# A change to a kernel

A Trainium2 kernel in raw Bass. Each change is traced through the code before it is run; then its result is given, and at the end why.

## The inputs

From the reference program:

~~~python
D_MODEL = 1024
BATCH = 1
SEQ = 512
DEPTH = 1
D_MIX = 2 * D_MODEL
D_CONV = D_MIX // 2
D_LRU = D_MIX - D_CONV
CONV_GROUPS = 8
LRU_HEADS = 8
LRU_HEAD_DIM = D_LRU // LRU_HEADS
CONV_KERNEL = 31
SHORT_CONV = 4
LRU_C = 8.0
D_IN = 3 * D_CONV + 2 * D_LRU
EPS = 1e-6
N_META = 16
GRID_W = 64
Q_BLOCK = 128
ROPE_THETA = 10000.0
MLA_HEADS = 4
Q_LORA = 256
KV_LORA = 128
NOPE_DIM = 128
ROPE_DIM = 64
V_DIM = 128
QK_DIM = NOPE_DIM + ROPE_DIM
GQA_HEADS = 4
GQA_KV_HEADS = 2
GQA_DIM = 128
AXIAL_HALF = GQA_DIM // 2
MLA_WIDTH = MLA_HEADS * V_DIM
GQA_WIDTH = GQA_HEADS * GQA_DIM
MIX_WIDTH = MLA_WIDTH + GQA_WIDTH
IN_SPLITS = (Q_LORA, KV_LORA, ROPE_DIM, GQA_HEADS * GQA_DIM, GQA_KV_HEADS * GQA_DIM, GQA_KV_HEADS * GQA_DIM)
IN_COLS = sum(IN_SPLITS)
IN_OFFSETS = tuple(int(o) for o in np.cumsum(IN_SPLITS)[:-1])
N_EXPERTS = 32
TOP_K = 4
D_FF = D_MODEL
SWIGLU_LIMIT = 7.0
SWIGLU_ALPHA = 1.702
RMS_EPS = 1e-6
LN_EPS = 1e-5
DEEPNORM_ALPHA = (2.0 * DEPTH) ** 0.25
def setup_inputs(seed=0):
    out = dict(first_inputs(seed))
    for name, value in second_inputs(seed + 1).items():
        if name != "x":
            out[name + "_2"] = value
    return out
def setup_inputs(seed=0):
    import zlib
    import numpy as np
    out = dict(_drawn_inputs(seed))
    spreads = {}
    factors = {'dw_b': 4.444,
     'cln_b': 6.888,
     'pw2_b': 3.803,
     'br': 8.0,
     'bi': 4.67,
     'g_q_a_2': 4.67,
     'g_q_gqa_2': 5.606,
     'g_k_gqa_2': 5.089,
     'b_router_2': 3.538,
     'b_gate_up_2': 8.0,
     'b_down_2': 6.41,
     'ln2_b_2': 2.853}
    for name, (base, spread) in spreads.items():
        noise = np.random.default_rng([zlib.crc32(name.encode()), seed]).standard_normal(out[name].shape)
        drawn = base * np.exp(spread * noise) if base else spread * noise
        out[name] = __import__('jax').numpy.asarray(drawn.astype(out[name].dtype))
    for name, factor in factors.items():
        out[name] = (out[name] * factor).astype(out[name].dtype)
    return out
~~~

## The kernel

This version passes the check below. Parts that the changes do not touch are left out, as marked.

~~~python
from contextlib import ExitStack
import math
import concourse.bass as bass
from concourse import mybir
F32 = mybir.dt.float32
F32R = mybir.dt.float32r
I32 = mybir.dt.int32
U32 = mybir.dt.uint32
ALU = mybir.AluOpType
ACT = mybir.ActivationFunctionType
AX = mybir.AxisListType
P = 128
D = 1024
KD = D // P
T = 512
TC = T // P
META = 16
L = T + META
LC = TC + 1
# ... lines 20 to 24 left out
E = 32
TOPK = 4
HM = 4
NOPE, ROPE = 128, 64
LIMIT = 7.0
SWALPHA = 1.702
# ... lines 31 to 47 left out
ROWS = {"gate_b": 0, "final_g": 1024, "ln_emb_g": 2048, "ln_emb_b": 3072, "ln1_g": 4096, "ln1_b": 5120, "g_qk": 6144,
        "b_router": 6400, "ln2_g": 6432, "ln2_b": 7456}
NROWS = 8480
RING1 = 3
TILE = 2048
N_MOD, N_IN, N_GATE, N_PW2, N_OUT, N_IN2, N_Q, N_KV, N_O = 8, 20, 4, 4, 8, 6, 1, 1, 4
# ... lines 54 to 61 left out
N_PHASE1 = T_O + N_O
EXPERT_TILES = 12
# ... lines 64 to 70 stand in the diff
    def go(self, ins):
        self.n += 1
        ins.then_inc(self.sem, 1)
    def wait(self):
        self.eng.wait_ge(self.sem, self.n)
    def link(self, ins):
        self.go(ins)
        self.wait()
def program(nc, a, out, h1_dram, y_dram):
    with ExitStack() as ctx:
        sems = {}
        def sig(name):
            if name not in sems:
                sems[name] = ctx.enter_context(nc.semaphore(name))
            return sems[name]
        def sb(name, shape, dt=F32):
            return ctx.enter_context(nc.sbuf_tensor(name, shape, dt))
        ps = ctx.enter_context(nc.psum_tensor("ps", [P, 8, 512], F32))
        ring = sb("ring", [P, RING1, TILE])
        chan = sb("chan", [P, NCHAN])
        const = sb("const", [P, NCONST])
        qk_rows = sb("qk_rows", [P, 2 * P + E])
# ... lines 93 to 103 stand in the diff
        def cst(name, lo=0, hi=None, p=P):
            o, n = CONST[name]
            return const[0:p, o + lo:o + (n if hi is None else hi)]
        class Area:
            def __init__(self, at=0):
                self.at = at
# ... lines 110 to 120 left out
        hT = m1.take(KD, T)
# ... lines 122 to 128 left out
        lru = m1.take(4, T)
# ... lines 130 to 136 stand in the diff
        x2 = Area(0).take(TC, D)
# ... lines 138 to 172 left out
        xe = m3.take(D)
        ysb = m3.take(D)
        actv = m3.take(D)
        glu = m3.take(2, T)
        gsig = m3.take(2, T)
        oh = m3.take(TC, P)
        posm = m3.take(TC, E)
        assert m3.at <= AT_H - KD * E
        ext = Area(after_h).take(SLOTS - RING1, TILE)
        m3 = Area(after_h + (SLOTS - RING1) * TILE)
        ln_rows = m3.take(2, D)
# ... lines 184 to 200 left out
        cur = m3.take(TC)
        dcur = m3.take(TC, 2)
        ybuf = [ext[:, q // 2, (q % 2) * D:(q % 2 + 1) * D] for q in range(TC)]
        bgu_raw = m3.take(2 * D)
        cols = {}
        used = [0]
        def col(name, n=None):
            if name not in cols:
                cols[name] = (used[0], n)
                used[0] += n
                assert used[0] <= 512
            o, n = cols[name]
            return small[:, o:o + n]
        c_act, c_sig, lam_abs, lam_e, lam_neg = (col(n, 8) for n in ("c_act", "c_sig", "lam_abs", "lam_e", "lam_neg"))
        rate, nrate, lam_z, shift, gain = (col(n, 8) for n in ("rate", "nrate", "lam_z", "shift", "gain"))
# ... lines 216 to 221 left out
        o_ss, o_ln, o_rstd = (col(n, 2 * TC) for n in ("o_ss", "o_ln", "o_rstd"))
        ln_var, ln_ln, ln_rstd = (col(n, TC) for n in ("ln_var", "ln_ln", "ln_rstd"))
# ... lines 224 to 229 stand in the diff
        gate_s = sb("gate_s", [P, 1])
        idx_s = sb("idx_s", [P, 1], I32)
# ... lines 232 to 236 left out
        ONE = cst("one")
        IDENT = cst("ident")
        tile_ready = [sig(f"tile{s}_ready") for s in range(SLOTS)]
        def wait_tile(eng, n):
            eng.wait_ge(tile_ready[n % RING1], 16 * (n // RING1 + 1))
        def tile(n):
            return ring[:, n % RING1, :]
# ... lines 244 to 261 left out
        Z_UNITS = [(g, t) for g in range(3) for t in range(LC) if (g, t) != (1, TC)]
# ... lines 263 to 282 stand in the diff
            eng.wait_ge(sig("list_ready"), 2)
        block = ctx.enter_context(nc.Block())
# ... lines 285 to 290 stand in the diff
                    sp.wait_ge(*last_use(n - RING1))
                sp.dma_start(dst, src).then_inc(tile_ready[n % RING1], 16)
# ... lines 293 to 306 left out
            for n in range(N_IN2):
                g, kk = n // 2, n % 2
                lo, w = ((0, 448), (448, 512), (960, 512))[g]
# ... lines 310 to 317 left out
            def expert_tile(j, e):
# ... lines 319 to 324 left out
                sp.dma_start(x.rearrange("p (k n) -> p k n", k=2), src.rearrange("o (k p) n -> p (o k) n", p=P)).then_inc(tile_ready[j % SLOTS], 16)
            for j in range(EXPERT_TILES):
                if j < RING1:
                    sp.wait_ge(*last_use(max(n for n in range(N_PHASE1) if n % RING1 == j)))
# ... lines 329 to 336 stand in the diff
            with sp.Fori(1, n_items) as i:
# ... lines 338 to 347 stand in the diff
                sp.dma_start(ybuf[t], y_dram[t * P:(t + 1) * P, :]).then_inc(sig(f"y{t}_in"), 16)
            for t in range(TC - 1):
                sp.wait_ge(sig("out_ready"), t + 1)
                sp.dma_start(out[t * P:(t + 1) * P, :], ybuf[t]).then_inc(sig("out_written"), 16)
            for q in range(2):
                sp.wait_ge(sig("last_ready"), q + 1)
                sp.dma_start(out[T - P:T, q * 512:(q + 1) * 512], ybuf[TC - 1][:, q * 512:(q + 1) * 512]).then_inc(sig("out_written"), 16)
            sp.wait_ge(sig("out_written"), 16 * (TC + 1))
        @block.gpsimd
# ... lines 357 to 362 stand in the diff
            pool.wait_ge(sig("u_ready"), 2 * N_IN)
# ... lines 364 to 366 left out
            for t in range(LC):
                r = rows_of(t)
                pool.wait_ge(sig("h_scaled"), t + 1)
# ... lines 370 to 380 left out
            load_rows(ln_rows[:, 0, :], "ln1_g", D, sig("ln1_rows_in"))
# ... lines 382 to 387 stand in the diff
                if t == 0:
                    pool.wait_ge(sig("ln1_rows_in"), 32)
                nc.gpsimd.tensor_tensor(h1[:, t, :], h1[:, t, :], ln_rows[:, 1, :], ALU.add).then_inc(sig("h1_ready"), 1)
# ... lines 391 to 412 left out
            n_items = pool.value_load(nint[0:1, 0:1], min_val=E, max_val=E + 16)
# ... lines 414 to 433 stand in the diff
                nc.gpsimd.tensor_copy(dcur[:, :, 1:2], gmat[:, :, bass.ds(e, 1)])
                nc.gpsimd.tensor_tensor(cur.rearrange("p (t o) -> p t o", o=1), posm[:, :, bass.ds(e, 1)],
                                        tlist[:, bass.ds(m + 1, 1)].rearrange("p (t o) -> p t o", o=1).to_broadcast([P, TC, 1]),
                                        ALU.subtract).then_inc(sig("cur_ready"), 1)
# ... lines 438 to 448 stand in the diff
            def lru_gates(pe, j):
# ... lines 450 to 453 left out
                if j == 0:
                    pe.wait_ge(sig("gates_in"), 32)
# ... lines 456 to 461 left out
                    i = nc.tensor.matmul(ps[:, 4, :], cst("mean"), vc[:, k, :], start=(k == 0), stop=(k == KD - 1))
# ... lines 463 to 466 left out
                    nc.tensor.matmul(ps[:, 5, :], cst("mean"), rep[:, k % 2, :], start=(k == 0), stop=(k == KD - 1)).then_inc(sig("vsq_summed"), 1)
            def attention(pe):
                mm = nc.tensor.matmul
# ... lines 470 to 484 left out
                def turn(u):
                    if u >= 1:
                        pe.wait_ge(sig("probT"), 2 * u)
                    pe.wait_ge(sig("prob"), u + 1)
                    for c in range(TC):
                        i = nc.tensor.transpose(ps[:, 4, c * P:(c + 1) * P], pr[:, u % 2, c * P:(c + 1) * P], IDENT)
                    i = nc.tensor.transpose(ps[0:META, 5, 0:P], pr[:, u % 2, T:L], IDENT)
                    i.then_inc(sig("probT_ps"), 1)
# ... lines 493 to 518 left out
            def turn(x, bank):
                for k in range(4):
                    i = nc.tensor.transpose(ps[:, bank, k * P:(k + 1) * P], x[:, k * P:(k + 1) * P], IDENT)
                return i
            def experts(pe):
# ... lines 524 to 538 left out
                for c in range(TC):
                    i = nc.tensor.transpose(ps[0:E, 5, c * P:(c + 1) * P], gmat[:, c, :], IDENT)
# ... lines 541 to 547 stand in the diff
                    for q in range(2):
                        mm(ps[:, 4 + 2 * (c % 2) + q, :], gT[0:E, c * P:(c + 1) * P], bdown[0:E, q * 512:(q + 1) * 512],
                           start=True, stop=True).then_inc(sig("bdown_ps"), 1)
# ... lines 551 to 612 stand in the diff
                if n >= 2:
                    pe.wait_ge(sig("u_taken"), n - 1)
                w = tile(T_IN + n).rearrange("p (k n) -> p k n", k=KD)
                for half in range(2):
                    for k in range(KD):
                        if n == 0 and half == 0:
                            pe.wait_ge(sig("hT"), k + 1)
# ... lines 620 to 706 left out
                    i = nc.tensor.transpose(ps[:, 0, j * P:j * P + r], src, cst("ident", 0, r, r))
# ... lines 708 to 714 left out
                    i = nc.tensor.transpose(ps[:, bank, j * P:j * P + r], src[0:r, j * P:(j + 1) * P], cst("ident", 0, r, r))
# ... lines 716 to 809 left out
        @block.scalar
# ... lines 811 to 825 stand in the diff
            act.wait_ge(sig("xsq_summed"), KD)
# ... lines 827 to 836 stand in the diff
                act.wait_ge(sig("gates_ps"), j + 1)
                if j == 0:
                    act.wait_ge(sig("rate"), 1)
                if j >= 1:
                    act.wait_ge(sig("ylru"), j)
                A(r, ps[:, b, :], ACT.Sigmoid, bias=ch("br", j)).then_inc(sig("gates_taken"), 1)
# ... lines 843 to 960 left out
            def probs(u):
                hh, qt = UNITS[u]
                scale = (NOPE + ROPE) ** -0.5 if hh < HM else P ** -0.5
# ... lines 964 to 966 left out
                A(pr[:, u % 2, :], ps[:, 2 * (u % 2):2 * (u % 2) + 2, :].rearrange("p a b -> p (a b)")[:, 0:L], ACT.Exp,
                  bias=nmaxs[:, u:u + 1], scale=scale, accum_out=psums[:, u:u + 1]).then_inc(sig("prob"), 1)
# ... lines 969 to 993 left out
            for t in range(TC):
                act.wait_ge(sig("h1T_ps"), t + 1)
                for q in range(2):
                    A(h1T[:, 4 * q:4 * q + 4, t * P:(t + 1) * P], ps[:, 2 * (t % 2) + q, :].rearrange("p (k n) -> p k n", k=4), ACT.Copy).then_inc(sig("h1T"), 1)
            for t in range(TC):
                act.wait_ge(sig("best"), 1)
                A(gates[:, t, :], v8[:, t, 0:TOPK], ACT.Exp, bias=nv0[:, t:t + 1], accum_out=gsum[:, t:t + 1]).then_inc(sig("gate_exp"), 1)
# ... lines 1001 to 1018 stand in the diff
                def split_high(lo, hi):
                    for c in range(lo, hi):
# ... lines 1021 to 1031 stand in the diff
                sigmoid(0)
                split_high(12, 16)
                act.wait_ge(sig("at_ps"), i * 2 + 1)
# ... lines 1035 to 1049 stand in the diff
                act.wait_ge(sig("ln2_var"), t + 1)
                A(ln_ln[:, t:t + 1], bn_mv[:, t, 1:2], ACT.Ln, bias=cst("eps5")).then_inc(sig("ln2_log"), 1)
                act.wait_ge(sig("ln2_log"), t + 1)
                A(ln_rstd[:, t:t + 1], ln_ln[:, t:t + 1], ACT.Exp, scale=-0.5).then_inc(sig("ln2_rstd"), 1)
                act.wait_ge(sig("ln2_shift"), t + 1)
                act.wait_ge(sig("ln2_rstd"), t + 1)
                A(ybuf[t], ybuf[t], ACT.Identity, scale=ln_rstd[:, t:t + 1], bias=ln_shift[:, t:t + 1]).then_inc(sig("ln2_normed"), 1)
        @block.vector
        def _(dve):
            V = nc.vector
            st = Steps(dve, sig("dve_step"))
            dve.wait_ge(sig("c_sig"), 1)
# ... lines 1062 to 1090 stand in the diff
            st.link(V.tensor_tensor(gain, ps[:, 5, 8:16], ch("mod_b", 8, 8), ALU.add))
            st.link(V.scalar_tensor_tensor(gain, gain, 1.0, ch("norm_g", 0, 8), ALU.add, ALU.mult))
            for k in range(KD):
                V.tensor_scalar(hT[:, k, :], hT[:, k, :], gain[:, k:k + 1], shift[:, k:k + 1], ALU.mult, ALU.add).then_inc(sig("hT"), 1)
# ... lines 1095 to 1125 left out
            for n in range(N_IN):
# ... lines 1127 to 1132 left out
                elif n < 16:
# ... lines 1134 to 1140 left out
                    x_ = xs[:, j % 2, :]
# ... lines 1142 to 1215 left out
                V.tensor_tensor(h[0:r, t, :], h[0:r, t, :], rows1[0:r, 1, :], ALU.mult).then_inc(sig("h_scaled"), 1)
# ... lines 1217 to 1224 left out
            def z_sums(unit):
                g, t = Z_UNITS[unit]
                r = rows_of(t)
                z, n_, at = ((zA, 3, 0), (zB, 4, 3), (zC, 2, 7))[g]
# ... lines 1229 to 1263 left out
            def rotate_heads(unit):
                g, t = Z_UNITS[unit]
                r = rows_of(t)
                z, n_, at, col0, first = ((zB, 4, 0, 0, AT_B), (zC, 2, 4, P, AT_C))[g - 1]
# ... lines 1268 to 1308 left out
            def nmax(u):
                hh, qt = UNITS[u]
                scale = (NOPE + ROPE) ** -0.5 if hh < HM else P ** -0.5
# ... lines 1312 to 1339 left out
                V.tensor_tensor(h1[:, t, :], h1[:, t, :], ln_rows[:, 0, :], ALU.mult).then_inc(sig("h_scaled"), 1)
# ... lines 1341 to 1379 left out
            st.link(V.scalar_tensor_tensor(posm.rearrange("p t e -> p (t e)"), ps[:, 3, 0:TC * E], 1.0, routed.rearrange("p t e -> p (t e)"), ALU.add, ALU.mult))
            st.go(V.tensor_scalar(posm, posm, -1.0, None, ALU.add))
# ... lines 1382 to 1411 stand in the diff
            st.link(V.tensor_tensor(ftmp, feq, cst("over_e"), ALU.mult))
# ... lines 1413 to 1416 left out
            for q, x in enumerate((ev, tv)):
# ... lines 1418 to 1423 stand in the diff
            st.go(V.tensor_copy(elist[:, E:2 * E], ps[:, 3, 0:E]))
# ... lines 1425 to 1435 left out
            dve.wait_ge(sig("bgu_hi"), 1)
            V.tensor_tensor(bgu[E:2 * E, :], bgu_raw[E:2 * E, :], bgu[E:2 * E, :], ALU.subtract).then_inc(sig("bgu_lo"), 1)
            st.link(V.tensor_scalar(spare, cst("tok", TC - 1, TC), float(P), None, ALU.add))
            V.tensor_copy(idx_s[:], spare).then_inc(sig("idxs_ready"), 1)
            V.memset(gate_s[:], 0.0).then_inc(sig("idxs_ready"), 1)
# ... lines 1441 to 1497 stand in the diff
                for q in range(2):
                    st.go(V.bn_stats(bn_part[:, t, 6 * q:6 * q + 6], ybuf[t][:, q * 512:(q + 1) * 512]))
# ... lines 1500 to 1505 left out
            def last_gain(t):
                dve.wait_ge(sig("ln2_normed"), t + 1)
                V.tensor_tensor(ybuf[t], ybuf[t], ln_rows[:, 0, :], ALU.mult).then_inc(sig("h_scaled"), 1)
            last_stats(0)
            for t in range(TC):
                last_shift(t)
# ... lines 1512 to 1518 stand in the diff
def _chunks(v):
# ... lines 1520 to 1592 left out
~~~

## The check

Each version is built for the chip and then run in the instruction-level simulator with its race detector on. The run must end, and the outputs must be finite and agree with the reference within bounds. A version can fail by a data race, a semaphore race, a deadlock, NaN or inf, wrong values, a read of memory that it has not written, or a refusal by the build. The simulator fills memory that was never written with NaN and refuses most reads of bytes that still belong to an earlier tile.

## Change 1, to the kernel above

~~~diff
--- before.py
+++ after.py
@@ -64,7 +64,8 @@
 SLOTS = 6
 CHUNKS = 2 * EXPERT_TILES
 SPLITS = 4
-BY_POOL = (6, 13, 18)
+PAIRS = CHUNKS // 2
+LEAD = SPLITS // 2
 class Steps:
     def __init__(self, eng, sem):
         self.eng, self.sem, self.n = eng, sem, 0
@@ -93,11 +94,11 @@
         small = sb("small", [P, 512])
         ARENA = 29760
         arena = sb("arena", [P, ARENA])
-        split = sb("split", [P, SPLITS, 2, D], F32R)
+        split = sb("split", [P, 2, SPLITS, D], F32R)
         xTs = sb("xTs", [P, 2, KD, P], F32R)
         aTs = sb("aTs", [P, 2, KD, P], F32R)
-        bgu = sb("bgu", [2 * E, 2 * D], F32R)
-        eo = sb("eo", [2 * E, P], F32R)
+        bgu = sb("bgu", [P, 2 * D], F32R)
+        eo = sb("eo", [P, P], F32R)
         def ch(name, k=0, n=1):
             o = CHAN[name][0] + k
             return chan[:, o:o + n]
@@ -130,7 +131,7 @@
         gates_w = m1.take(2 * KD, P)
         crep = m1.take(KD, P)
         gate1 = m1.take(D)
-        mod_row = lru.rearrange("p a b -> p (a b)")
+        mod_acc = lru.rearrange("p a b -> p (a b)")
         rep = m1.take(2, T)
         rows1 = Area(m1.at - 2 * T - D - 3 * D).take(3, D)
         scs = Area(KD * T).take(KD, T)
@@ -224,6 +225,7 @@
         nv0, gsum = col("nv0", TC), col("gsum", TC)
         ev, tv = col("ev", 1), col("tv", 1)
         spare, ln_shift = col("spare", 1), col("ln_shift", TC)
+        top, sig_top, mark = col("top", 1), col("sig_top", 1), col("mark", 2)
         i8 = sb("i8", [P, TC, 8], U32)
         idx_g = sb("idx_g", [P, 1], I32)
         pair = sb("pair", [P, 2])
@@ -263,20 +265,17 @@
         AT_A, AT_B, AT_C, AT_QP = 0, LC, LC + TC, 2 * LC + TC
         UNITS = [(hh, qt) for hh in range(8) for qt in range(TC)]
         loads_before = [len([n for n in range(N_PHASE1) if n % RING1 == s_]) if s_ < RING1 else 0 for s_ in range(SLOTS)]
-        def low_ready(i, c):
-            if c in BY_POOL:
-                return sig("lo_pool"), i * len(BY_POOL) + (BY_POOL.index(c) + 1)
-            return sig("lo_ready"), i * (CHUNKS - len(BY_POOL)) + len([x for x in range(c + 1) if x not in BY_POOL])
-        def low_chunk(tt, i, c):
-            return tt(split[:, c % SPLITS, 1, :], chunk(c), split[:, c % SPLITS, 0, :], ALU.subtract).then_inc(low_ready(0, c)[0], 1)
         def both_rows(tt, e):
-            ident = cst("ident", 0, 2 * E, 2 * E)
-            return tt(eo[:], ident[:, bass.ds(e, 1)].to_broadcast([2 * E, P]), ident[:, bass.ds(e + E, 1)].to_broadcast([2 * E, P]),
+            ident = cst("ident")
+            return tt(eo[:], ident[:, bass.ds(e, 1)].to_broadcast([P, P]), ident[:, bass.ds(e + E, 1)].to_broadcast([P, P]),
                       ALU.add).then_inc(sig("eo_ready"), 1)
         def chunk(c):
             j = c // 2 % SLOTS
             x = ring[:, j, :] if j < RING1 else ext[:, j - RING1, :]
             return x[:, (c % 2) * D:(c % 2 + 1) * D]
+        def chunk_pair(p):
+            j = p % SLOTS
+            return ring[:, j, :] if j < RING1 else ext[:, j - RING1, :]
         def wait_alone(eng, sem, value):
             eng.wait_ge(sig("list_ready"), 1)
             eng.wait_ge(sem, value)
@@ -285,6 +284,8 @@
         @block.sync
         def _(sp):
             sp.dma_start(chan[:], a["chan"]).then_inc(sig("chan_in"), 16)
+            for k in range(KD):
+                sp.dma_start(hT[:, k, :], a["xT"][k * P:(k + 1) * P, :]).then_inc(sig("xT_in"), 16)
             sp.dma_start(const[:], a["const"]).then_inc(sig("const_in"), 16)
             def load(n, dst, src):
                 if n >= RING1:
@@ -329,8 +330,7 @@
                 elif j == RING1:
                     sp.wait_ge(sig("logits_ps"), 1)
                 elif j >= SLOTS:
-                    for c in (2 * (j - SLOTS), 2 * (j - SLOTS) + 1):
-                        sp.wait_ge(*low_ready(0, c))
+                    sp.wait_ge(sig("lo_ready"), LEAD + (j - SLOTS + 1))
                 expert_tile(j, 0)
             sp.wait_ge(sig("list_ready"), 3)
             n_items = sp.value_load(nint[0:1, 0:1], min_val=E, max_val=E + 16)
@@ -338,10 +338,7 @@
                 e = sp.value_load(eint[0:1, bass.ds(i, 1)], min_val=0, max_val=E - 1)
                 for j in range(EXPERT_TILES):
                     before = (i - 1) if j < SLOTS else i
-                    c = 2 * ((j - SLOTS) % EXPERT_TILES)
-                    for by_pool in sorted({c in BY_POOL, c + 1 in BY_POOL}):
-                        signal, count = low_ready(before, c + 1 if (c + 1 in BY_POOL) == by_pool else c)
-                        wait_alone(sp, signal, sp.to_reg(count))
+                    wait_alone(sp, sig("lo_ready"), sp.to_reg(before * PAIRS + (LEAD + (j - SLOTS) % EXPERT_TILES + 1)))
                     expert_tile(j, e)
             wait_alone(sp, sig("scattered"), n_items * 16 + 16)
             for t in range(TC):
@@ -357,6 +354,28 @@
         def _(pool):
             nc.gpsimd.memset(v[:, :, 0:TAPS - 1], 0.0).then_inc(sig("pads_zero"), 1)
             nc.gpsimd.memset(lxb[:, :, 0:STAPS - 1], 0.0).then_inc(sig("pads_zero"), 1)
+            pst = Steps(pool, sig("pool_step"))
+            G = nc.gpsimd
+            pool.wait_ge(sig("lam_ratio"), 1)
+            z_, zz, se = lam_z, rate, nrate
+            pst.link(G.tensor_tensor(zz, z_, z_, ALU.mult))
+            pst.link(G.memset(se, 1.0 / 21))
+            for q in range(19, 0, -2):
+                pst.link(G.tensor_tensor(se, se, zz, ALU.mult))
+                pst.link(G.tensor_scalar(se, se, 1.0 / q, None, ALU.add))
+            pst.link(G.tensor_tensor(se, se, z_, ALU.mult))
+            pst.link(G.tensor_scalar(zz, lam_neg, 0.0, 8.0, ALU.max, ALU.mult))
+            pst.link(G.tensor_scalar(se, se, 16.0, None, ALU.mult))
+            pst.link(G.tensor_tensor(zz, zz, se, ALU.add))
+            G.tensor_scalar(se, zz, -1.0, None, ALU.mult).then_inc(sig("rate"), 1)
+            pool.wait_ge(sig("const_in"), 16)
+            pool.wait_ge(sig("c_act"), 1)
+            for k in range(KD):
+                G.tensor_scalar(crep[:, k, :], cst("ones"), c_act[:, k:k + 1], None, ALU.mult).then_inc(sig("crep"), 1)
+            pool.wait_ge(sig("mod_used"), N_MOD)
+            pool.dma_start(gates_w[:, 0:KD, :], a["wr"].rearrange("h d e -> d h e")).then_inc(sig("gates_in"), 16)
+            pool.dma_start(gates_w[:, KD:, :], a["wi"].rearrange("h d e -> d h e")).then_inc(sig("gates_in"), 16)
+            pool.dma_start(gate1[:], a["rows"][:, ROWS["gate_b"]:ROWS["gate_b"] + D].partition_broadcast(P)).then_inc(sig("gateb_in"), 16)
             pool.wait_ge(sig("gate_used"), N_GATE)
             pool.dma_start(rows1.rearrange("p a b -> p (a b)"),
                            a["rows"][:, ROWS["final_g"]:ROWS["final_g"] + 3 * D].partition_broadcast(P)).then_inc(sig("rows1_in"), 16)
@@ -382,6 +401,8 @@
             load_rows(ln_rows[:, 1, :], "ln1_b", D, sig("ln1_rows_in"))
             for q in range(2):
                 pool.dma_start(bgu_raw[q * E:(q + 1) * E, :], a["b_gate_up_2"][:, :]).then_inc(sig("bgu_in"), 16)
+            nc.gpsimd.memset(bgu_raw[2 * E:, :], 0.0).then_inc(sig("pads_zero"), 1)
+            pool.wait_ge(sig("pads_zero"), 3)
             pool.dma_start(bdown[0:E, :], a["b_down_2"][:, :]).then_inc(sig("bias_in"), 16)
             for t in range(TC):
                 pool.wait_ge(sig("h_scaled"), LC + t + 1)
@@ -414,20 +435,15 @@
             def scatter():
                 nc.gpsimd.indirect_dma_start(out=y_dram, out_offset=bass.IndirectOffsetOnAxis(idx_s[:, 0:1], 0), in_=ysb, in_offset=None,
                                              bounds_check=last_row, oob_is_err=True, compute_op=ALU.add).then_inc(sig("scattered"), 16)
-            def low_part(i, c):
-                pool.wait_ge(sig("hi_ready"), i * CHUNKS + (c + 1))
-                low_chunk(nc.gpsimd.tensor_tensor, i, c)
             outputs = pool.to_reg(n_items + 1)
             pool.wait_ge(sig("y_begun"), 16 * (TC + 1))
             with pool.Fori(1, n_items + 1) as m:
                 i = m - 1
                 wait_alone(pool, sig("y_ready"), m)
                 scatter()
-                low_part(i, BY_POOL[0])
                 wait_alone(pool, sig("idx_ready"), m)
                 gather()
-                for c in BY_POOL[1:]:
-                    low_part(i, c)
+                wait_alone(pool, sig("hi_used"), pool.to_reg(i * CHUNKS + (SPLITS + 11)))
                 e = pool.value_load(eint[0:1, bass.ds(m, 1)], min_val=0, max_val=E - 1)
                 both_rows(nc.gpsimd.tensor_tensor, e)
                 e = pool.value_load(eint[0:1, bass.ds(m + 1, 1)], min_val=0, max_val=E - 1)
@@ -438,11 +454,6 @@
             wait_alone(pool, sig("y_ready"), outputs)
             scatter()
             wait_alone(pool, sig("gathered"), n_items * 16 + 16)
-            for t in range(TC - 1):
-                pool.wait_ge(sig("h_scaled"), LC + TC + t + 1)
-                if t == 0:
-                    pool.wait_ge(sig("rows3_in"), 32)
-                nc.gpsimd.tensor_tensor(ybuf[t], ybuf[t], ln_rows[:, 1, :], ALU.add).then_inc(sig("out_ready"), 1)
         @block.tensor
         def _(pe):
             mm = nc.tensor.matmul
@@ -541,7 +552,7 @@
                 i.then_inc(sig("lists_ps"), 1)
                 pe.wait_ge(sig("gT"), 1)
                 pe.wait_ge(sig("bias_in"), 16)
-                pe.wait_ge(sig("idx0_ready"), 1)
+                pe.wait_ge(sig("pair_ready"), 1)
                 for c in range(TC):
                     if c >= 2:
                         pe.wait_ge(sig("acc"), 2 * (c - 1))
@@ -551,62 +562,65 @@
                 pe.wait_ge(sig("acc"), 2 * TC)
                 pe.wait_ge(sig("bgu_lo"), 1)
                 pe.wait_ge(sig("gathered"), 16)
-                nc.tensor.transpose(ps[:, 7, 0:P], xe[:, 0:P], IDENT).then_inc(sig("split_used"), SPLITS)
+                nc.tensor.transpose(ps[:, 7, 0:P], xe[:, 0:P], IDENT).then_inc(sig("hi_used"), SPLITS)
+                nc.tensor.transpose(ps[:, 7, 0:P], xe[:, 0:P], IDENT).then_inc(sig("lo_used"), SPLITS // 2)
                 turn(xe[:, 0:512], 7).then_inc(sig("xt_ps"), 1)
-                turn(xe[:, 512:1024], 6).then_inc(sig("xt_ps"), 1)
+                turn(xe[:, 512:1024], 1).then_inc(sig("xt_ps"), 1)
                 pe.wait_ge(sig("list_ready"), 3)
                 n_items = pe.value_load(nint[0:1, 0:1], min_val=E, max_val=E + 16)
                 with pe.Fori(0, n_items) as i:
-                    def product(c, banks, lhs, k, start, stop):
-                        pe.wait_ge(*low_ready(i, c))
-                        w = split[:, c % SPLITS]
-                        for n_, (x_, w_) in enumerate(((0, 0), (0, 1), (1, 0))):
-                            for q in range(2):
-                                m = mm(ps[:, banks + q, :], lhs[:, x_, k, :], w[:, w_, q * 512:(q + 1) * 512],
-                                       start=(start and n_ == 0), stop=(stop and n_ == 2))
-                        m.then_inc(sig("split_used"), 1)
-                    pe.wait_ge(sig("eo_ready"), i + 1)
+                    def product(c, banks, lhs, k, x_, w_, start, stop):
+                        w = split[:, w_, c % SPLITS, :]
+                        for q in range(2):
+                            m = mm(ps[:, banks + q, :], lhs[:, x_, k, :], w[:, q * 512:(q + 1) * 512], start=start, stop=stop)
+                        return m
+                    def pair(p, banks, lhs, k, start, stop):
+                        for n_ in range(2):
+                            c = 2 * p + n_
+                            pe.wait_ge(sig("hi_ready"), i * CHUNKS + (c + 1))
+                            product(c, banks, lhs, k + n_, 0, 0, start and n_ == 0, False)
+                            product(c, banks, lhs, k + n_, 1, 0, False, False).then_inc(sig("hi_used"), 1)
+                        pe.wait_ge(sig("lo_ready"), i * PAIRS + (LEAD + p + 1))
+                        product(2 * p, banks, lhs, k, 0, 1, False, False)
+                        product(2 * p + 1, banks, lhs, k + 1, 0, 1, False, stop).then_inc(sig("lo_used"), 1)
                     pe.wait_ge(sig("xt_lo"), i * 2 + 2)
                     for half in range(2):
                         pe.wait_ge(sig("lin_ready"), i * 2 + (half + 1))
-                        for q in range(2):
-                            mm(ps[:, 2 * half + q, :], eo[:], bgu[:, half * D + q * 512:half * D + (q + 1) * 512], start=True, stop=False)
-                        for k in range(KD):
-                            if half == 1 and k == 5:
+                        for p in range(4):
+                            if p == 1:
+                                if half == 0:
+                                    pe.wait_ge(sig("eo_ready"), i + 1)
+                                for q in range(2):
+                                    mm(ps[:, 2 * half + q, :], eo[:], bgu[:, half * D + q * 512:half * D + (q + 1) * 512], start=False, stop=False)
+                            if half == 1 and p == 2:
                                 pe.wait_ge(sig("act_ready"), i * 2 + 1)
                                 turn(actv[:, 0:512], 6).then_inc(sig("at_ps"), 1)
-                            product(8 * half + k, 2 * half, xTs, k, False, k == KD - 1)
+                            pair(4 * half + p, 2 * half, xTs, 2 * p, p == 0, p == 3)
                         if half == 0:
                             pe.wait_ge(sig("oh_ready"), i + 2)
                             pe.wait_ge(sig("y_ready"), i + 1)
                             item_index()
-                    pe.wait_ge(sig("gathered"), i * 16 + 32)
-                    turn(xe[:, 0:512], 7).then_inc(sig("xt_ps"), 1)
                     pe.wait_ge(sig("idx_ready"), i + 1)
-                    for k in range(KD):
-                        if k == 3:
+                    pe.wait_ge(sig("pair_ready"), i + 2)
+                    for p in range(4):
+                        if p == 0:
+                            pe.wait_ge(sig("at_lo"), i * 2 + 3)
+                        if p == 1:
                             pe.wait_ge(sig("act_ready"), i * 2 + 2)
-                            pe.wait_ge(sig("at_lo"), i * 2 + 3)
                             turn(actv[:, 512:1024], 6).then_inc(sig("at_ps"), 1)
-                        if k == 4:
+                            pe.wait_ge(sig("gathered"), i * 16 + 32)
+                            turn(xe[:, 0:512], 7).then_inc(sig("xt_ps"), 1)
+                            turn(xe[:, 512:1024], 1).then_inc(sig("xt_ps"), 1)
+                        if p == 2:
                             pe.wait_ge(sig("at_lo"), i * 2 + 4)
-                        if k == 5:
-                            turn(xe[:, 512:1024], 6).then_inc(sig("xt_ps"), 1)
-                        product(16 + k, 4, aTs, k, k == 0, k == KD - 1)
-            pe.wait_ge(sig("c_act"), 1)
-            for k in range(KD):
-                wait_tile(pe, k)
-                for q in range(4):
-                    i = mm(ps[0:1, q, :], c_act[:, k:k + 1], tile(k)[:, q * 512:(q + 1) * 512], start=(k == 0), stop=(k == KD - 1))
-                i.then_inc(sig("mod_used"), 1)
-                if k == 3:
-                    pe.wait_ge(sig("const_in"), 16)
-                    for kk in range(KD):
-                        pe.wait_ge(sig("xsq"), kk + 1)
-                        mm(ps[:, 4, :], cst("mean"), rep[:, kk % 2, :], start=(kk == 0), stop=(kk == KD - 1)).then_inc(sig("xsq_summed"), 1)
-            pe.wait_ge(sig("mod_row"), 2)
+                        pair(8 + p, 4, aTs, 2 * p, p == 0, p == 3)
+            pe.wait_ge(sig("const_in"), 16)
+            for kk in range(KD):
+                pe.wait_ge(sig("xsq"), kk + 1)
+                mm(ps[:, 4, :], cst("mean"), rep[:, kk % 2, :], start=(kk == 0), stop=(kk == KD - 1)).then_inc(sig("xsq_summed"), 1)
+            pe.wait_ge(sig("mod_used"), N_MOD)
             for m in range(2 * KD):
-                i = mm(ps[:, 5, m:m + 1], mod_row[0:1, m * P:(m + 1) * P], cst("one", p=1), start=True, stop=True)
+                i = mm(ps[:, 5, m:m + 1], mod_acc[:, m * P:(m + 1) * P], ONE, start=True, stop=True)
             i.then_inc(sig("mod_cols"), 1)
             for n in range(N_IN):
                 wait_tile(pe, T_IN + n)
@@ -811,15 +825,13 @@
         def _(act):
             A = nc.scalar.activation
             st = Steps(act, sig("act_step"))
-            for k in range(KD):
-                act.dma_start(hT[:, k, :], a["xT"][k * P:(k + 1) * P, :]).then_inc(sig("xT_in"), 16)
-            act.dma_start(gates_w[:, 0:KD, :], a["wr"].rearrange("h d e -> d h e")).then_inc(sig("gates_in"), 16)
-            act.dma_start(gates_w[:, KD:, :], a["wi"].rearrange("h d e -> d h e")).then_inc(sig("gates_in"), 16)
-            act.dma_start(gate1[:], a["rows"][:, ROWS["gate_b"]:ROWS["gate_b"] + D].partition_broadcast(P)).then_inc(sig("gateb_in"), 16)
             act.wait_ge(sig("chan_in"), 16)
             A(c_sig, ch("c", 0, 8), ACT.Sigmoid).then_inc(sig("c_sig"), 1)
-            act.wait_ge(sig("xT_in"), 16 * KD)
+            act.wait_ge(sig("lam_abs"), 1)
+            nc.scalar.preload_act_table_set("natural_log_exp_and_others")
+            A(lam_e, lam_abs, ACT.Exp, scale=-1.0).then_inc(sig("lam_exp"), 1)
             for k in range(KD):
+                act.wait_ge(sig("xT_in"), 16 * KD)
                 if k >= 2:
                     act.wait_ge(sig("xsq_summed"), k - 1)
                 A(rep[:, k % 2, :], hT[:, k, :], ACT.Square).then_inc(sig("xsq"), 1)
@@ -827,10 +839,6 @@
             act.wait_ge(sig("const_in"), 16)
             st.link(A(rep[:, 0, :], ps[:, 4, :], ACT.Ln, bias=cst("eps6")))
             A(rep[:, 1, :], rep[:, 0, :], ACT.Exp, scale=-0.5).then_inc(sig("rstd"), 1)
-            act.wait_ge(sig("lam_abs"), 1)
-            A(lam_e, lam_abs, ACT.Exp, scale=-1.0).then_inc(sig("lam_exp"), 1)
-            act.wait_ge(sig("mod_used"), N_MOD)
-            A(mod_row[0:1, 0:D], ps[0:1, 0:2, :].rearrange("p a b -> p (a b)"), ACT.Copy).then_inc(sig("mod_row"), 1)
             def lru_act(j):
                 r, ig, s, al = (lru[:, q, :] for q in range(4))
                 b = 4 + 2 * (j % 2)
@@ -1001,18 +1009,19 @@
             act.wait_ge(sig("lists_ps"), 3)
             A(gT[0:E, :], ps[0:E, 5, :], ACT.Copy).then_inc(sig("gT"), 1)
             act.wait_ge(sig("bgu_in"), 32)
-            A(bgu[:], bgu_raw[0:2 * E, :], ACT.Copy).then_inc(sig("bgu_hi"), 1)
+            act.wait_ge(sig("pads_zero"), 3)
+            A(bgu[:], bgu_raw, ACT.Copy).then_inc(sig("bgu_hi"), 1)
             def high(x, q, bank, signal):
                 A(x[:, 0, 4 * q:4 * q + 4, :], ps[:, bank, :].rearrange("p (k n) -> p k n", k=4), ACT.Copy).then_inc(signal, 1)
             for q in range(2):
                 act.wait_ge(sig("xt_ps"), q + 1)
-                high(xTs, q, 7 - q, sig("xt_hi"))
+                high(xTs, q, 7 - 6 * q, sig("xt_hi"))
             act.wait_ge(sig("list_ready"), 3)
             act.wait_ge(sig("gate_exp"), TC)
             A(unused, ONE, ACT.Sigmoid)
             n_items = act.value_load(nint[0:1, 0:1], min_val=E, max_val=E + 16)
             def output(n):
-                act.wait_ge(sig("split_used"), n * CHUNKS + SPLITS)
+                act.wait_ge(sig("lo_used"), n * PAIRS + SPLITS // 2)
                 act.wait_ge(sig("idxs_ready"), n * 2 + 2)
                 A(ysb, ps[:, 4:6, :].rearrange("p a b -> p (a b)"), ACT.Copy, scale=gate_s[:]).then_inc(sig("y_ready"), 1)
             with act.Fori(0, n_items) as i:
@@ -1021,11 +1030,16 @@
                         if c % 2 == 0:
                             j = c // 2
                             act.wait_ge(tile_ready[j % SLOTS], i * 32 + 16 * (loads_before[j % SLOTS] + j // SLOTS + 1))
-                        act.wait_ge(sig("split_used"), i * CHUNKS + (c + 1))
-                        A(split[:, c % SPLITS, 0, :], chunk(c), ACT.Copy).then_inc(sig("hi_ready"), 1)
+                        act.wait_ge(sig("hi_used"), i * CHUNKS + (c + 1))
+                        if c % 2 == 0:
+                            act.wait_ge(sig("lo_ready"), i * PAIRS + (c // 2 + 1))
+                        A(split[:, 0, c % SPLITS, :], chunk(c), ACT.Copy).then_inc(sig("hi_ready"), 1)
                 def sigmoid(half):
+                    act.wait_ge(sig("lo_used"), i * PAIRS + (4 * (half + 1) + SPLITS // 2))
+                    gu = ps[:, 2 * half:2 * half + 2, :].rearrange("p b (n o) -> p (b n) o", o=2)
+                    A(glu[:, half, :], gu[:, :, 0], ACT.Relu, scale=-1.0, bias=top).then_inc(sig("glu_ready"), 1)
                     act.wait_ge(sig("glu_ready"), i * 2 + (half + 1))
-                    A(gsig[:, half, :], glu[:, half, :], ACT.Sigmoid, scale=SWALPHA).then_inc(sig("gsig_ready"), 1)
+                    A(gsig[:, half, :], glu[:, half, :], ACT.Sigmoid, scale=-SWALPHA, bias=sig_top).then_inc(sig("gsig_ready"), 1)
                 split_high(0, 4)
                 output(i)
                 split_high(4, 12)
@@ -1035,15 +1049,13 @@
                 high(aTs, 0, 6, sig("at_hi"))
                 split_high(16, 19)
                 sigmoid(1)
-                split_high(19, 20)
-                act.wait_ge(sig("xt_ps"), i * 2 + 3)
-                high(xTs, 0, 7, sig("xt_hi"))
-                split_high(20, 23)
+                split_high(19, 22)
                 act.wait_ge(sig("at_ps"), i * 2 + 2)
                 high(aTs, 1, 6, sig("at_hi"))
-                split_high(23, 24)
-                act.wait_ge(sig("xt_ps"), i * 2 + 4)
-                high(xTs, 1, 6, sig("xt_hi"))
+                for q in range(2):
+                    act.wait_ge(sig("xt_ps"), i * 2 + 3 + q)
+                    high(xTs, q, 7 - 6 * q, sig("xt_hi"))
+                split_high(22, 24)
             output(n_items)
             nc.scalar.preload_act_table_set("natural_log_exp_and_others")
             for t in range(TC):
@@ -1062,29 +1074,22 @@
             V.tensor_tensor(c_act, ch("c", 0, 8), c_sig, ALU.mult).then_inc(sig("c_act"), 1)
             st.link(V.tensor_scalar(lam_neg, ch("lam", 0, 8), -1.0, None, ALU.mult))
             V.tensor_tensor(lam_abs, ch("lam", 0, 8), lam_neg, ALU.max).then_inc(sig("lam_abs"), 1)
-            dve.wait_ge(sig("lam_exp"), 1)
-            e_, z_, zz, se = lam_e, lam_z, rate, nrate
-            st.link(V.tensor_scalar(z_, e_, 2.0, None, ALU.add))
-            st.link(V.reciprocal(zz, z_))
-            st.link(V.tensor_tensor(z_, zz, e_, ALU.mult))
-            st.link(V.tensor_tensor(zz, z_, z_, ALU.mult))
-            st.link(V.memset(se, 1.0 / 21))
-            for q in range(19, 0, -2):
-                st.link(V.tensor_tensor(se, se, zz, ALU.mult))
-                st.link(V.tensor_scalar(se, se, 1.0 / q, None, ALU.add))
-            st.link(V.tensor_tensor(se, se, z_, ALU.mult))
-            st.link(V.tensor_scalar(zz, lam_neg, 0.0, 8.0, ALU.max, ALU.mult))
-            st.link(V.tensor_scalar(se, se, 16.0, None, ALU.mult))
-            st.link(V.tensor_tensor(zz, zz, se, ALU.add))
-            V.tensor_scalar(se, zz, -1.0, None, ALU.mult).then_inc(sig("rate"), 1)
-            dve.wait_ge(sig("const_in"), 16)
+            dve.wait_ge(sig("c_act"), 1)
             for k in range(KD):
-                V.tensor_scalar(crep[:, k, :], cst("ones"), c_act[:, k:k + 1], None, ALU.mult).then_inc(sig("crep"), 1)
-            dve.wait_ge(sig("rstd"), 1)
-            for k in range(KD):
-                st.go(V.tensor_tensor(hT[:, k, :], hT[:, k, :], rep[:, 1, :], ALU.mult))
-            dve.wait_ge(sig("mod_used"), N_MOD)
-            V.tensor_copy(mod_row[0:1, D:2 * D], ps[0:1, 2:4, :].rearrange("p a b -> p (a b)")).then_inc(sig("mod_row"), 1)
+                wait_tile(dve, k)
+                if k == 0:
+                    V.tensor_scalar(mod_acc, tile(k), c_act[:, k:k + 1], None, ALU.mult).then_inc(sig("mod_used"), 1)
+                    dve.wait_ge(sig("lam_exp"), 1)
+                    st.link(V.tensor_scalar(lam_z, lam_e, 2.0, None, ALU.add))
+                    st.link(V.reciprocal(rate, lam_z))
+                    V.tensor_tensor(lam_z, rate, lam_e, ALU.mult).then_inc(sig("lam_ratio"), 1)
+                else:
+                    dve.wait_ge(sig("mod_used"), k)
+                    V.scalar_tensor_tensor(mod_acc, tile(k), c_act[:, k:k + 1], mod_acc, ALU.mult, ALU.add).then_inc(sig("mod_used"), 1)
+                if k == 4:
+                    dve.wait_ge(sig("rstd"), 1)
+                    for kk in range(KD):
+                        st.go(V.tensor_tensor(hT[:, kk, :], hT[:, kk, :], rep[:, 1, :], ALU.mult))
             dve.wait_ge(sig("mod_cols"), 1)
             dve.wait_ge(sig("chan_in"), 16)
             st.go(V.tensor_tensor(shift, ps[:, 5, 0:8], ch("mod_b", 0, 8), ALU.add))
@@ -1382,30 +1387,24 @@
             for t in range(3):
                 st.go(V.tensor_scalar(flags[:, :, t], ps[:, 3, TC * E:(TC + 1) * E], float(P * (t + 1)), None, ALU.is_gt))
             st.link(V.tensor_scalar(dcur[:, :, 0], cst("tok"), -NONE, None, ALU.add))
-            class ItemSteps:
-                def __init__(self, i, per, before):
-                    self.i, self.per, self.before, self.n = i, per, before, 0
-                def link(self, ins):
-                    self.n += 1
-                    ins.then_inc(sig("item_step"), 1)
-                    dve.wait_ge(sig("item_step"), self.i * self.per + (self.before + self.n))
-            PER = 2
             def slots_of(m, s):
-                s.link(V.tensor_copy(cur.rearrange("p (t o) -> p t o", o=1), posm[:, :, m:m + 1]))
+                s.go(V.tensor_copy(cur.rearrange("p (t o) -> p t o", o=1), posm[:, :, m:m + 1]))
                 s.link(V.tensor_copy(dcur[:, :, 1:2], gmat[:, :, m:m + 1]))
-                one_hot()
             def one_hot():
                 V.tensor_tensor(oh, cst("iota").rearrange("p (o e) -> p o e", o=1).to_broadcast([P, TC, P]), spread(cur, P),
                                 ALU.is_equal).then_inc(sig("oh_ready"), 1)
             def row_numbers(signal):
-                V.tensor_copy(pair[:], ps[:, 4, 0:2]).then_inc(sig("idx2_ready"), 1)
                 V.tensor_scalar(idx_g[:], ps[:, 4, 0:1], NONE, None, ALU.add).then_inc(signal, 1)
+            def rows_and_gates():
+                V.tensor_copy(pair[:], ps[:, 4, 0:2]).then_inc(sig("pair_ready"), 1)
             def low(x, q, bank, signal):
                 V.tensor_tensor(x[:, 1, 4 * q:4 * q + 4, :], ps[:, bank, :].rearrange("p (k n) -> p k n", k=4),
                                 x[:, 0, 4 * q:4 * q + 4, :], ALU.subtract).then_inc(signal, 1)
-            s = ItemSteps(0, 0, 0)
             dve.wait_ge(sig("masks"), 2)
-            slots_of(0, s)
+            st.go(V.memset(top, LIMIT))
+            st.go(V.memset(sig_top, SWALPHA * LIMIT))
+            slots_of(0, st)
+            one_hot()
             fl = flags.rearrange("p e t -> p (e t)")
             st.link(V.tensor_tensor_scan(fsum, cst("ones", 0, 96), fl, 0.0, ALU.mult, ALU.add))
             st.link(V.scalar_tensor_tensor(feq, fsum, cst("part1"), fl, ALU.is_equal, ALU.mult))
@@ -1418,6 +1417,7 @@
                 V.tensor_scalar(evb[:, q, :], cst("ones"), x, None, ALU.mult).then_inc(sig("over_ready"), 1)
             dve.wait_ge(sig("idx_ps"), 1)
             row_numbers(sig("idx0_ready"))
+            rows_and_gates()
             st.go(V.tensor_copy(elist[:, 0:E], cst("iota", 0, E)))
             st.go(V.memset(tlist[:, 0:E], 0.0))
             dve.wait_ge(sig("lists_ps"), 2)
@@ -1441,57 +1441,68 @@
             V.memset(glu[:, 0, 0:1], 0.0).then_inc(sig("lin_ready"), 2)
             V.memset(glu[:, 1, 0:1], 0.0).then_inc(sig("at_lo"), 2)
             both_rows(V.tensor_tensor, 0)
-            slots_of(1, s)
-            before = s.n
+            slots_of(1, st)
+            V.memset(mark[:, 0:1], 0.0).then_inc(sig("cur_ready"), 1)
+            V.memset(mark[:, 1:2], 0.0).then_inc(sig("lo_ready"), LEAD)
             for q in range(2):
                 dve.wait_ge(sig("xt_hi"), q + 1)
-                low(xTs, q, 7 - q, sig("xt_lo"))
+                low(xTs, q, 7 - 6 * q, sig("xt_lo"))
             dve.wait_ge(sig("lin_ready"), 2)
             dve.wait_ge(sig("at_lo"), 2)
             n_items = dve.value_load(nint[0:1, 0:1], min_val=E, max_val=E + 16)
             with dve.Fori(0, n_items) as i:
-                s = ItemSteps(i, PER, before)
-                def split_low(lo, hi):
-                    for c in [x for x in range(lo, hi) if x not in BY_POOL]:
-                        dve.wait_ge(sig("hi_ready"), i * CHUNKS + (c + 1))
-                        low_chunk(V.tensor_tensor, i, c)
-                def swiglu(half):
-                    dve.wait_ge(sig("split_used"), i * CHUNKS + (8 * (half + 1) + SPLITS))
+                def split_low(p):
+                    s_ = slice(2 * p % SPLITS, 2 * p % SPLITS + 2)
+                    dve.wait_ge(sig("hi_ready"), i * CHUNKS + (2 * p + 2))
+                    dve.wait_ge(sig("lo_used"), i * PAIRS + (p + 1))
+                    V.tensor_tensor(split[:, 1, s_, :].rearrange("p a b -> p (a b)"), chunk_pair(p),
+                                    split[:, 0, s_, :].rearrange("p a b -> p (a b)"), ALU.subtract).then_inc(sig("lo_ready"), 1)
+                def clip_linear(half):
+                    dve.wait_ge(sig("glu_ready"), i * 2 + (half + 1))
                     gu = ps[:, 2 * half:2 * half + 2, :].rearrange("p b (n o) -> p (b n) o", o=2)
-                    g_, a_ = glu[:, half, :], actv[:, half * 512:(half + 1) * 512]
-                    V.tensor_scalar(g_, gu[:, :, 0], LIMIT, None, ALU.min).then_inc(sig("glu_ready"), 1)
-                    V.tensor_scalar(a_, gu[:, :, 1], LIMIT, -LIMIT, ALU.min, ALU.max).then_inc(sig("lin_ready"), 1)
+                    V.tensor_scalar(actv[:, half * 512:(half + 1) * 512], gu[:, :, 1], LIMIT, -LIMIT, ALU.min, ALU.max)
+                def gate_part(half):
+                    gu = ps[:, 2 * half:2 * half + 2, :].rearrange("p b (n o) -> p (b n) o", o=2)
+                    dve.wait_ge(sig("gsig_ready"), i * 2 + (half + 1))
+                    V.scalar_tensor_tensor(gsig[:, half, :], gu[:, :, 0], LIMIT, gsig[:, half, :], ALU.min, ALU.mult).then_inc(sig("lin_ready"), 1)
+                def activation(half):
+                    a_ = actv[:, half * 512:(half + 1) * 512]
                     dve.wait_ge(sig("lin_ready"), i * 2 + (half + 3))
-                    dve.wait_ge(sig("glu_ready"), i * 2 + (half + 1))
-                    s.link(V.scalar_tensor_tensor(a_, a_, 1.0, g_, ALU.add, ALU.mult))
-                    dve.wait_ge(sig("gsig_ready"), i * 2 + (half + 1))
-                    V.tensor_tensor(a_, a_, gsig[:, half, :], ALU.mult).then_inc(sig("act_ready"), 1)
-                split_low(0, 12)
+                    V.scalar_tensor_tensor(a_, a_, 1.0, gsig[:, half, :], ALU.add, ALU.mult).then_inc(sig("act_ready"), 1)
+                for p in range(4):
+                    split_low(p)
+                dve.wait_ge(sig("cur_ready"), i + 1)
+                one_hot()
+                split_low(4)
+                dve.wait_ge(sig("idx_ps"), i + 2)
+                dve.wait_ge(sig("gathered"), i * 16 + 16)
+                row_numbers(sig("idx_ready"))
+                split_low(5)
+                clip_linear(0)
+                gate_part(0)
+                activation(0)
+                split_low(6)
                 dve.wait_ge(sig("scattered"), i * 16 + 16)
-                dve.wait_ge(sig("idx2_ready"), i + 1)
+                dve.wait_ge(sig("pair_ready"), i + 1)
                 V.tensor_copy(gate_s[:], pair[:, 1:2]).then_inc(sig("idxs_ready"), 1)
                 V.tensor_scalar(idx_s[:], pair[:, 0:1], NONE, spare, ALU.add, ALU.min).then_inc(sig("idxs_ready"), 1)
                 dve.wait_ge(sig("idxs_ready"), i * 2 + 4)
-                dve.wait_ge(sig("idx_ps"), i + 2)
-                dve.wait_ge(sig("gathered"), i * 16 + 16)
-                row_numbers(sig("idx_ready"))
-                swiglu(0)
-                split_low(12, 16)
+                rows_and_gates()
+                split_low(7)
                 dve.wait_ge(sig("at_hi"), i * 2 + 1)
                 low(aTs, 0, 6, sig("at_lo"))
-                split_low(16, 18)
-                swiglu(1)
-                split_low(18, 21)
-                dve.wait_ge(sig("xt_hi"), i * 2 + 3)
-                low(xTs, 0, 7, sig("xt_lo"))
+                split_low(8)
+                clip_linear(1)
+                gate_part(1)
+                activation(1)
+                split_low(9)
                 dve.wait_ge(sig("at_hi"), i * 2 + 2)
                 low(aTs, 1, 6, sig("at_lo"))
-                split_low(21, 24)
-                dve.wait_ge(sig("xt_hi"), i * 2 + 4)
-                low(xTs, 1, 6, sig("xt_lo"))
-                dve.wait_ge(sig("cur_ready"), i + 1)
-                one_hot()
-                assert s.n == PER, s.n
+                split_low(10)
+                for q in range(2):
+                    dve.wait_ge(sig("xt_hi"), i * 2 + 3 + q)
+                    low(xTs, q, 7 - 6 * q, sig("xt_lo"))
+                split_low(11)
             dve.wait_ge(sig("rows3_in"), 32)
             def last_stats(t):
                 dve.wait_ge(sig(f"y{t}_in"), 16)
@@ -1512,7 +1523,9 @@
                 if t + 1 < TC:
                     last_stats(t + 1)
                 last_gain(t)
-            dve.wait_ge(sig("h_scaled"), LC + 2 * TC)
+                dve.wait_ge(sig("h_scaled"), LC + TC + t + 1)
+                if t < TC - 1:
+                    V.tensor_tensor(ybuf[t], ybuf[t], ln_rows[:, 1, :], ALU.add).then_inc(sig("out_ready"), 1)
             for q in range(2):
                 x = ybuf[TC - 1][:, q * 512:(q + 1) * 512]
                 V.tensor_tensor(x, x, ln_rows[:, 1, q * 512:(q + 1) * 512], ALU.add).then_inc(sig("last_ready"), 1)
~~~

### Trace

1. Hunks in order.
   - Constants: BY_POOL goes; PAIRS=12, LEAD=2.
   - SBUF: split becomes [P,2,4,D]; bgu and eo grow to 128 partitions; mod_acc [P,2048] takes lru's bytes; columns top, sig_top, mark.
   - Helpers: low_ready and low_chunk go; both_rows spans 128 rows; chunk_pair is new.
   - sync: loads hT; ring reloads wait on lo_ready.
   - gpsimd: lambda series, crep, gates_w and gate1 loads, bgu_raw memset; low parts and final adds go; waits on hi_used.
   - tensor: hi_used and lo_used; xe's second half goes to bank 1; bias moves to p==1; modulation becomes a column sum.
   - scalar: new waits, Relu form, order of splits.
   - vector: modulation accumulate, pair splits, new swiglu, one_hot moved, final adds.

2. Space. split keeps 4*2*D elements. An SBUF tensor with fewer partitions still reserves its bytes on all 128, so bgu and eo cost nothing more. small gains 4 columns under an assert at 512, whose full total is left out.

3. Modulation. mod_acc is 4*512=2048 wide, one tile. DVE trip k=0 writes tile*c_act and makes mod_used 1; trip k waits `mod_used, k` before reading mod_acc, so the in-place chain is ordered; trip 7 makes 8. Each trip has `wait_tile(dve, k)`. The count per tile is the one PE gave, which suits a reload waiting for tile n's use; last_use itself is left out. PE waits 8, then 16 matmuls of mod_acc[:, m*P:(m+1)*P] against ONE sum over partitions. This equals the old row product. lru is overwritten by ACT only after gates_ps, a later PE matmul, and the Trainium skill's TensorE page says matmuls complete in program order.

4. Can the k==4 wait on rstd deadlock? ACT needs lam_abs (given before the loop), xT_in 128 and xsq_summed; PE does xsq first, needing const_in only. The hT and const loads precede the tile loads on sync. No cycle. lam_exp at k==0 needs only lam_abs.

5. Does the removed DVE wait on const_in expose a const read? DVE's next use of const is after mod_cols, and PE incremented that after its own const_in wait. Closed. Pool and ACT wait on const_in themselves.

6. Pool series. DVE links lam_neg, lam_z and rate before `then_inc(sig("lam_ratio"), 1)`; Pool waits for it, then overwrites rate and nrate, linking each step. The last write increments rate, which ACT awaits. All operands are SBUF. crep follows const_in and c_act. gates_w and gate1 loads are plain Pool DMAs, counted at 32 in all for gates_in; rows1, which lies on crep and gates_w, still waits gate_used.

7. Bias. bgu_raw rows 0–63 come by DMA, 64–127 from the memset (pads_zero 3). ACT waits bgu_in 32 and pads_zero 3 before copying all 128 rows, so no unwritten byte enters. Rows 64–127 of bgu are zero, and eo is zero there because e+E≤63. The memset sits beside the DMA into the same columns; the waits that free that arena region are in left-out lines. Moving the bias to p==1 with start=False is right: pair 0 gave start=True on both banks.
   The eo rewrite waits hi_used 24i+15. With 4 credits this means 11 chunks, chunk 10; the last eo matmul precedes pair 5, which begins with chunk 10. Ordered.

8. High-slot reuse. Chunk c waits hi_used 24i+c+1. With the 4 credits that is chunk c-4 consumed. For even c, lo_ready 12i+c/2+1 with 2 credits is pair c/2-2 subtracted, the DVE reader of both old slots. Trip c=4: hi_used 5 is chunk 0, lo_ready 3 is pair 0. At i=1, c=0: hi_used 25 is chunk 20 and lo_ready 13 is pair 10. Correct.

9. Low slots and ring. split_low(p) waits hi_ready 2p+2 and lo_used p+1, which is pair p-2 consumed. PE waits lo_ready 2+p+1, pair p. Sync's j=6 waits 3, pair 0; in the loop j=0 waits 12(i-1)+9, pair 6 of the previous item, the second tenant of slot 0. ACT's read of the tile is covered because DVE waited hi_ready.

10. Deadlock trace, item 0.
   - DVE lows 0–3, one_hot (cur_ready 1 from the mark memset), low 4, then idx_ps 2.
   - PE finishes pairs 0–3, needs oh_ready 2 and y_ready 1; ACT's output(0) needs lo_used 2 and idxs_ready 2, both present. item_index runs.
   - Low 5; ACT splits through chunk 11 need chunk 7 and pair 3, present; sigmoid(0) needs lo_used 6, pair 3.
   - act_ready 1 frees at_ps. Chunks 12–15 need pair 5, done before clip_linear(0).
   - Low 7 needs hi_ready 16, issued by ACT before its at_ps wait, and pair 5. sigmoid(1) needs lo_used 10, pair 7.
   - Chunks 20 and 21 need chunks 16 and 17 from pair 8, and low 8, which precedes clip_linear(1). PE's pair 8 needs at_lo 3 and pair_ready 2, both earlier on DVE.
   - at_ps 2 needs act_ready 2; low 9 needs hi_ready 20, met; pair 9 is followed by at_lo 4, met after at_hi 2.
   - Chunks 22–23 need pair 9; low 11 needs hi_ready 24, which ACT gives after its xt_hi increments. No cycle.

11. Bank 1 is the new sharing. The turn of xe[:,512:] comes after `act_ready, i*2+2`; DVE's reads of banks 0–1 precede it on DVE, and ACT's Relu signalled glu_ready before them. ACT reads bank 1, then DVE after xt_hi, and PE's next start there waits xt_lo 2(i+1)+2. Ordered. In the prologue, routing use of bank 1 is partly in left-out lines; the visible h1T readers come well before.

12. Other banks. ACT's Relu on banks 2h, 2h+1 precedes DVE's clip through glu_ready, so they never overlap. Bank 4: idx_ready and pair_ready are both awaited before pair 8; item_index waits y_ready. Bank 6's reuse is behind at_lo, bank 7's behind xt_lo.

13. Swiglu values. Relu(7-g)=7-min(g,7); Sigmoid(-a*that+7a)=sigmoid(a*min(g,7)); then min(g,7)*sig and (lin+1)*that. Same formula. top and sig_top are linked on DVE before list_ready, which ACT awaits.

14. clip_linear carries no increment. Is actv read too early? gate_part follows it, and activation waits lin_ready of gate_part. The Trainium skill's VectorE page says the semaphore, or one intervening DVE op, removes the stale read, and its PSUM page says the queue is strict FIFO. Here both stand between. Closed.

15. cur_ready has increments from DVE and Pool. Pool's first follows idx_ready 1, which DVE gives after its wait on 1, so the wait cannot be met by the other. eo_ready: Pool's first is behind hi_used 15, after PE's use of DVE's.

16. Tail. DVE waits its own h_scaled LC+TC+t+1 before adding, rows3_in was awaited, and out_ready has three increments for sync's three waits. The final two halves follow count LC+2TC.

17. No printed line leads to a fault. The riskiest new access is the bank 1 transpose, closed by act_ready before it and xt_lo after it; the bgu_raw memset rests partly on unseen waits. The forecast is a pass.

Verdict before the run: it passes the check (chance of passing: 80 in 100).

### Result

The version passed the check. It also gave the right result on a Trainium2 chip.

## Why change 1 passed

A near version failed with a data race:

~~~text
RaceCondition: Serialization hazard (Pool instruction with Q7 core 0 writing SBUF partitions 64-79 then Pool instruction with Q7 core 4 writing SBUF partitions 64-79): the earlier instruction is Pool instruction #62 and engine Pool is only synchronized with Pool instructions through #53 when the current instruction issues; two Q7 cores both reading, or both writing, the same 16 SBUF partitions at the same time can corrupt data and hang the Pool engine (seen on trn2 hardware). Make the Pool engine wait for the earlier instruction's completion before it issues the current one.
Earlier instruction:
[cut]
~~~

From that version to this one:

~~~diff
--- before.py
+++ after.py
@@ -403,4 +403,5 @@
                 pool.dma_start(bgu_raw[q * E:(q + 1) * E, :], a["b_gate_up_2"][:, :]).then_inc(sig("bgu_in"), 16)
             nc.gpsimd.memset(bgu_raw[2 * E:, :], 0.0).then_inc(sig("pads_zero"), 1)
+            pool.wait_ge(sig("pads_zero"), 3)
             pool.dma_start(bdown[0:E, :], a["b_down_2"][:, :]).then_inc(sig("bias_in"), 16)
             for t in range(TC):
~~~

The weak place is a Pool instruction that starts at partition 64. `nc.gpsimd.memset(bgu_raw[2 * E:, :], 0.0)` begins there, and Q7 cores are counted from the operand's start partition, so core 0 writes partitions 64-79. The next printed Pool compute instruction, the add into `h1[:, t, :]`, starts at partition 0, so core 4 writes 64-79. Queue order does not separate the cores: the Trainium skill's GPSIMD page says consecutive Pool instructions are no barrier between them. The `h_scaled` wait before that add is met by VectorE, which had not itself waited for the memset, directly or through another engine, and so does not show the memset complete.

The added `pool.wait_ge(sig("pads_zero"), 3)` does. Two earlier pad memsets and this one are its three printed increments, so a count of 3 needs this memset finished. Without that line the run reported "Q7 core 0 writing SBUF partitions 64-79 then Pool instruction with Q7 core 4 writing SBUF partitions 64-79". The earlier instruction is the memset and the later one likely the `h1` add; the printed message cuts the names. The rule about two cores writing the same 16 partitions comes from the message. The different bytes written do not matter to it.

Elsewhere the new credit counts (`hi_used`, `lo_used`, `lo_ready`) keep the split slots ordered; the PSUM banks are ordered by `lo_used` together with other waits, such as those on `glu_ready`, `lin_ready`, `act_ready`, `at_lo` and `xt_lo`.

The trace in hindsight. The forecast was right, but it did not weigh the risk that the near version exposes. Step 7 saw the memset and the wait for 3, yet used that count only for ACT's copy; the Pool wait and the core overlap were not examined. Step 17 ranked the bank 1 transpose as riskiest. Steps 8 to 12 carried the verdict, and their recounted credits, pairs and banks agree with the code. Steps 3, 7, 11 and 17 rested partly on left-out lines: `last_use`, the waits that free the memset's arena region, and the earlier use of bank 1. The run settles these for the simulator, and the chip gave the right result.

To carry over. When a change adds a Pool instruction whose operand starts at a partition other than 0, map its Q7 cores from that start and, where a later Pool instruction also reads, or also writes, the same 16 partitions through another core, check that a wait or an explicit drain on Pool itself covers the earlier one's completion before Pool issues the later one.
